# A change to a kernel

A Trainium2 kernel in raw Bass. Each change is traced through the code before it is run; then its result is given, and at the end why.

## The inputs

From the reference program:

~~~python
D_MODEL = 1024
BATCH = 1
SEQ = 512
DEPTH = 1
GRID_W = 64
CTX_LEN = 256
N_MIX_GROUPS = 4
D_GROUP = D_MODEL // N_MIX_GROUPS
D_MIX = N_MIX_GROUPS * D_GROUP
A_HEADS = 4
A_QK = 32
A_V = D_GROUP // A_HEADS
Q_BLOCK = 128
ROPE_BASE = 10000.0
B_HEADS = 4
B_DIM = D_GROUP // B_HEADS
WIN_R = 8
WIN_C = 16
POOL_SIZES = (2, 4, 8, 16)
POOL_CH = D_GROUP // len(POOL_SIZES)
HY_CH = D_GROUP
HY_ORDER = 2
HY_SHORT = 3
HY_BANDS = 16
HY_EMB = 1 + 2 * HY_BANDS
HY_HIDDEN = 64
HY_SIN_FREQ = 1.0
HY_MIN_DECAY = math.log(1e-2) / 1.5
HY_MAX_DECAY = math.log(1e-2) / 0.3
D_IN = 2 * A_HEADS * 2 * A_QK + A_HEADS * A_V + 3 * B_HEADS * B_DIM + D_GROUP + (HY_ORDER + 1) * HY_CH
N_EXPERTS = 16
N_EXPERT_GROUPS = 4
TOPK_GROUPS = 1
TOP_K = 2
D_EXPERT = 512
EPS = 1e-6
F32 = jnp.float32
ATTN_HEADS = 8
KV_HEADS = 2
Q_PER_KV = ATTN_HEADS // KV_HEADS
HEAD_DIM = 64
D_ATTN = ATTN_HEADS * HEAD_DIM
D_KV = KV_HEADS * HEAD_DIM
WINDOW = 128
BLOCK = 128
NUM_BUCKETS = 32
D_SSM = 512
def setup_inputs(seed=0):
    out = dict(first_inputs(seed))
    for name, value in second_inputs(seed + 1).items():
        if name != "x":
            out[name + "_2"] = value
    return out
def setup_inputs(seed=0):
    import zlib
    import numpy as np
    out = dict(_drawn_inputs(seed))
    spreads = {}
    factors = {'a_lambda': 8.0,
     'b_rpb': 8.0,
     'norm_gain_2': 8.0,
     'b_gate_2': 8.0,
     'attn_sink_2': 8.0,
     'rel_bias_table_2': 3.624,
     'ssm_a_re_2': 64.0,
     'ssm_a_im_2': 47.6,
     'ssm_log_dt_2': 49.744,
     'ssm_b_re_2': 64.0,
     'ssm_b_im_2': 64.0,
     'ssm_c_re_2': 64.0,
     'ssm_c_im_2': 64.0,
     'b_glu_2': 39.57}
    for name, (base, spread) in spreads.items():
        noise = np.random.default_rng([zlib.crc32(name.encode()), seed]).standard_normal(out[name].shape)
        drawn = base * np.exp(spread * noise) if base else spread * noise
        out[name] = jnp.asarray(drawn.astype(out[name].dtype))
    for name, factor in factors.items():
        out[name] = (out[name] * factor).astype(out[name].dtype)
    return out
~~~

## The kernel

This version passes the check below. Parts that the changes do not touch are left out, as marked.

~~~python
from contextlib import ExitStack
import math
import numpy as np
import concourse.bass as bass
from concourse import mybir
F32 = mybir.dt.float32
F32R = mybir.dt.float32r
ALU = mybir.AluOpType
ACT = mybir.ActivationFunctionType
AX_X = mybir.AxisListType.X
P = 128
D = 1024
KD = D // P
T = 512
C = 256
TC = T + C
QT = T // P
KT = TC // P
EPS = 1e-6
# ... lines 20 to 22 left out
HEADS = 4
# ... lines 24 to 33 left out
HY = 256
# ... lines 35 to 57 left out
ROW = {}
# ... lines 59 to 108 left out
        key = SECOND_CONV[turn[1]]
        return key, "act" if key[0] == "u_tr" else "dve"
    if kind == "s" and a == "g":
        turn = turn[0:2]
    return (a, *turn), ("dve" if kind == "o" else "act")
def units_of_block_one():
# ... lines 115 to 121 stand in the diff
    u += [(("hy", 2), "act"), ada(7), (("aq",), "act"), ada_tr(7), (("ak",), "act"), ada(8)]
    u += [(("aq_rot",), "dve"), (("ak_rot",), "dve"), ada_tr(8), (("ak_ctx",), "act")]
    u += [(("av", 0), "act"), ada(9), (("av", 1), "act"), (("bq",), "act"), ada_tr(9), ada(10), (("bk",), "act")]
# ... lines 125 to 142 left out
        for n, (key, engine) in enumerate(units):
# ... lines 144 to 157 left out
CH = 16
# ... lines 159 to 209 left out
def two_blocks(nc, xT_d, ctxT_d, slabs_d, vec_d, row_d, small_d, tab_d, bias_b_d, moe_d, g_bias_d, ssm_B_d,
# ... lines 211 to 213 left out
    with ExitStack() as ctx:
        twin = {}
        def sb(name, shape):
            start = nc.sbuf_base
            whole = ctx.enter_context(nc.sbuf_tensor(name, shape, F32))
            if name in ("hT", "ring", "arena"):
                twin[name] = nc.alloc_sbuf_tensor_at(name + "_r", shape, F32R, offset=start)
            return whole
# ... lines 222 to 224 left out
        xT = sb("xT", [P, KD, T])
        gsq, gain4, nst = sb("gsq", [P, KD]), sb("gain4", [P, KD]), sb("nst", [P, 2, QT])
        hT = sb("hT", [P, KD, TC])
        ring = sb("ring", [P, RING, SLAB])
        vec = sb("vec", [P, NVEC])
        row = sb("row", [P, ROW["f_b3"][0]])
        ident = sb("ident", [P, P])
        ones = sb("ones", [P, P])
# ... lines 233 to 238 stand in the diff
        fnorm = sb("fnorm", [P, 4])
        lam = sb("lam", [P, 8])
        stat = sb("stat", [P, 8, 8])
        tie_t = sb("tie_t", [P, 2, 4, 4])
        o_root = sb("o_root", [P, QT * HEADS])
        post = sb("post", [P, 2, 256])
        router_w = sb("router_w", [P, KD, EXPERTS])
        arena = sb("arena", [P, 26640 + 1056 + 512])
        mixT = hT[:, :, 0:T]
        hT_flat = hT[:].rearrange("p k t -> p (k t)")
        def region(start, shape):
            n = int(np.prod(shape))
            assert start + n <= arena.shape[1], (start, shape)
            names = "abcd"[:len(shape)]
            flat = arena[:, start:start + n]
            if len(shape) == 1:
                return flat
            return flat.rearrange(f"p ({' '.join(names)}) -> p {' '.join(names)}",
                                  **{c: s for c, s in zip(names, shape)})
        R_FWD, R_INV, R_KS, R_HY, R_QKV = 0, 4096, 8192, 12288, 12288 + 6160
# ... lines 259 to 261 left out
        filt = region(R_INV, [QT, 2, 2, HY])
        spec = region(R_KS, [QT, 2, 512])
        f_b3 = region(R_HY, [2, 2, HY])
        decay = region(R_HY + 1024, [QT, HY])
        z_emb = region(R_HY + 2048, [512])
        f_w = region(R_HY + 2560, [64 + 64 + 1024])[0:HY_HID]
# ... lines 268 to 273 stand in the diff
        hy_u = region(R_HY + 6 * (T + 2), [6, T])
        rope = region(R_INV, [2, T])
        rot = region(R_INV + 1024, [P])
# ... lines 277 to 279 left out
        k_a = region(R_QKV + 1024, [2, TC])
        v_a = region(R_QKV + 2560, [KT, 256])
        q_b = region(R_QKV + 4096, [2, T])
        k_b = region(R_QKV + 5120, [2, TC])
        v_b = region(R_QKV + 6656, [KT, 256])
        prob_a = hT[:, 0:4].rearrange("p (i c) t -> p i c t", i=2)
        probT_a = region(R_QKV, [TC])
# ... lines 287 to 400 left out
        def ringed(*shape):
            n = int(np.prod(shape))
            flat = ring[:, 0:2].rearrange("p a b -> p (a b)")[:, in_ring[0]:in_ring[0] + n]
# ... lines 404 to 469 left out
        def V(name, lo=0, hi=None):
            a, b = VEC[name]
            return vec[:, a + lo:(b if hi is None else a + hi)]
# ... lines 473 to 475 left out
        s_filled = sem("s_filled")
        s_act_read = sem("s_act_read")
        s_dve_read = sem("s_dve_read")
# ... lines 479 to 491 left out
        s_dve = sem("s_dve")
# ... lines 493 to 501 left out
        s_sq = sem("s_sq")
        s_hmul = sem("s_hmul")
# ... lines 504 to 510 left out
        s_lam = sem("s_lam")
        s_lam_e = sem("s_lam_e")
        s_mean = sem("s_mean")
# ... lines 514 to 551 left out
        s_gsq, s_diag = sem("s_gsq"), sem("s_diag")
# ... lines 553 to 593 left out
        def bank(key, half):
            return PS[:, 2 * U.slot(key) + half, :]
        def both(key):
            s = U.slot(key)
            return PS[:, 2 * s:2 * s + 2, :].rearrange("p a b -> p (a b)")
# ... lines 599 to 602 left out
        def read(eng, key):
            eng.wait_ge(s_act_read if U.by[key] == "act" else s_dve_read, U.released[key])
        def filled(eng, key):
            eng.wait_ge(s_filled, U.full(key))
# ... lines 607 to 618 left out
        def _(sp):
            sp.dma_start(vec[:], vec_d).then_inc(s_small, 16)
            sp.dma_start(row[:], row_d[:, 0:ROW["f_b3"][0]]).then_inc(s_small, 16)
            sp.dma_start(ident[:], small_d["ident"]).then_inc(s_small, 16)
# ... lines 623 to 646 left out
            sp.dma_start(arena[:, R_HY:R_HY + 1024], row_d[:, ROW["f_b3"][0]:]).then_inc(s_decay_in, 16)
# ... lines 648 to 652 left out
            sp.dma_start(xT[:], xT_d).then_inc(s_x, 16)
            sp.dma_start(hT[:, :, T:TC], ctxT_d).then_inc(s_x, 16)
            for n in range(4, 6):
                load(n)
# ... lines 657 to 663 stand in the diff
                load(n)
            sp.wait_ge(s_rope, 4)
            sp.dma_start(inv, tab_d["inv"]).then_inc(s_inv_in, 16)
# ... lines 667 to 671 left out
            def stack(to, of, parts):
                for h in range(2):
                    for c in range(2):
                        rows = slice(64 * h + 32 * c, 64 * h + 32 * c + 32)
                        for b in parts:
                            sp.dma_start(as_float(to[32 * b:32 * b + 32, 2 * h + c:2 * h + c + 5:4]),
                                         as_float(of[rows])).then_inc(s_stack, 16)
# ... lines 679 to 686 left out
            sp.dma_start(y_rows[P * EXPERTS:], tab_d["no_token"].broadcast_to([P * OVER_MAX, D])).then_inc(s_y_clear, 16)
# ... lines 688 to 738 left out
            last = expert_of(tiles - 1)
# ... lines 740 to 764 left out
            def direct_rows(q):
# ... lines 766 to 768 left out
                for s in range(STEP):
                    rows = slice(CH * s, CH * s + CH)
# ... lines 771 to 806 left out
            for k in range(KD):
                sp.wait_ge(s_final, k + 1)
                sp.dma_start(out_d[:, k], hT[:, k, 0:T]).then_inc(s_out, 16)
            sp.wait_ge(s_out, 16 * KD)
        @block.gpsimd
        def _(pool):
            nc.gpsimd.memset(ones[:], 1.0).then_inc(s_const, 1)
            nc.gpsimd.memset(silu_c, 0.0).then_inc(s_const, 1)
            pool.wait_ge(s_decay_in, 32)
            for t in range(QT):
                pool.wait_ge(s_filt_raw, t + 1)
# ... lines 818 to 824 stand in the diff
            nc.gpsimd.memset(pool_u[:, :, T + POOL_PAD:], 0.0).then_inc(s_pad, 1)
            pool.wait_ge(s_pad, 4)
            def load_bc(q):
                cols = slice(CH * GQ * q, CH * GQ * (q + 1))
# ... lines 829 to 831 left out
            for q in range(Q_SSM):
# ... lines 833 to 841 left out
                pool.dma_start(prep_at(q, "D"), prep_D.rearrange("p a b -> p (a b)")).then_inc(s_out_ed, 16)
# ... lines 843 to 852 left out
            for level, half in enumerate((1, 1, 2, 4)):
# ... lines 854 to 864 left out
                rows = slice(64 * half_of, 64 * half_of + 64)
                nc.gpsimd.tensor_tensor(pool_d[rows, group, :], dst[rows, group, POOL_PAD:POOL_PAD + T],
                                        pool_inv[rows, group, :], ALU.mult).then_inc(s_pool, 1)
# ... lines 868 to 939 left out
        def _(act):
            steps = [0]
            def then(ins):
                steps[0] += 1
                ins.then_inc(s_act, 1)
                act.wait_ge(s_act, steps[0])
            act.wait_ge(s_small, 64)
            act.wait_ge(s_const, 2)
            nc.scalar.activation(silu_c[:, :, 0], V("c"), ACT.Silu).then_inc(s_silu, 1)
            nc.scalar.activation(silu_c[:, :, 1], V("c_ctx"), ACT.Silu).then_inc(s_silu, 1)
            def ada_copy(j):
# ... lines 951 to 953 left out
                nc.scalar.activation(ada_row, bank(("ada", j), 0), ACT.Copy).then_inc(s_act_read, 1)
# ... lines 955 to 960 left out
            def root(job, x):
                act.wait_ge(s_mean, job)
                nc.scalar.activation(x, x, ACT.Sqrt).then_inc(s_root, 1)
            for t in range(QT):
# ... lines 965 to 967 left out
                nc.scalar.activation(filt[:, t], filt[:, t], ACT.Square).then_inc(s_filt_sq, 1)
            def spectrum(f):
                filled(act, ("spec", f))
                nc.scalar.activation(spec[:, f].rearrange("p a b -> p (a b)"), both(("spec", f)),
                                     ACT.Copy).then_inc(s_act_read, 1)
            act.wait_ge(s_x, 32)
            filled(act, ("f3", 3))
            act.wait_ge(s_filt_w, QT)
            for k in range(KD):
                if k % 4 == 0:
# ... lines 978 to 994 stand in the diff
            def two(key, n=512):
                s = U.slot(key)
                return PS[:, 2 * s:2 * s + 2, 0:n]
            nc.scalar.activation(ssm_p[:, 9], V("log_dt"), ACT.Exp).then_inc(s_ssm_e, 1)
            act.wait_ge(s_ssm_a, 1)
            nc.scalar.activation(ssm_p[:, 9], ssm_p[:, 0], ACT.Exp).then_inc(s_ssm_e, 1)
            nc.scalar.activation(ssm_p[:, 10], ssm_p[:, 0], ACT.Exp, scale=float(STEP)).then_inc(s_ssm_e, 1)
# ... lines 1002 to 1026 left out
            for c in range(6):
                nc.scalar.activation(hy_u[:, c], hy_raw[:, c, 1:T + 1], ACT.Identity, bias=V("short_b", c, c + 1),
                                     scale=V("short_w", 6 + c, 7 + c)).then_inc(s_conv0, 1)
# ... lines 1030 to 1034 left out
            nc.scalar.activation(rounded(q_hi_a), q_a, ACT.Copy).then_inc(s_qk_hi, 1)
# ... lines 1036 to 1078 left out
            for a in ("a", "b"):
                base = 0 if a == "a" else 2 * n
                for turn in turns(a, n):
                    key, reader = unit_of(a, turn)
                    i = turn[-1]
                    if turn[0] == "s":
# ... lines 1085 to 1089 left out
                        nc.scalar.activation(prob_a[:, i % 2, c] if a == "a" else prob_b[i % 2], both(key)[:, 0:TC], ACT.Exp,
                                             bias=stat[:, j % 8, 0:1], scale=1.0,
                                             accum_out=stat[:, j % 8, 1:2]).then_inc(s_act_read, 1)
                    elif turn[0] == "s_b":
# ... lines 1094 to 1097 left out
                        nc.scalar.activation(prob_b[turn[1]], both(key)[:, 0:TC], ACT.Exp, bias=stat[:, j % 8, 0:1], scale=1.0,
                                             accum_out=stat[:, j % 8, 1:2]).then_inc(s_act_read, 1)
                    elif turn[0] == "t":
# ... lines 1101 to 1105 left out
                        nc.scalar.activation(probT_a if a == "a" else probT_b, both(key)[:, 0:TC], ACT.Copy).then_inc(s_act_read, 1)
                        if a == "b":
                            during_b(i + 1)
                    elif turn[0] == "conv":
                        if key[0] == "u_tr":
                            copy_unit(key, hy_tm.rearrange("p a b -> p (a b)"), both(key))
# ... lines 1112 to 1114 left out
                    elif turn[0] == "pm":
                        filled(act, key)
                        for g in range(2):
                            ins = nc.scalar.activation(pooled[g], halves(bank(key, g)), ACT.Copy, scale=V("pool_scale", g, g + 1))
                        ins.then_inc(s_act_read, 1)
                    elif turn[0] == "ot_a":
                        filled(act, key)
                        nc.scalar.activation(mixT[:, 0:2], both(key).rearrange("p (a b) -> p a b", a=2),
                                             ACT.Copy).then_inc(s_act_read, 1)
# ... lines 1124 to 1130 stand in the diff
            for k in range(2, 4):
                mix_high(k)
            wo_high(1)
            wo_high(2)
            act.wait_ge(s_rt_w, 2)
            for out, scale in ((shift_diag, mod[:, 24:32, 0]), (gain_diag, gain2[:])):
                for k in range(KD):
                    ins = nc.scalar.activation(out[:, k], ident[:], ACT.Copy, scale=scale[:, k:k + 1])
                ins.then_inc(s_diags, 1)
            wo_high(3)
            copy_unit(("sr",), shift_rows, both(("sr",)))
            read(act, ("sr",))
            nc.scalar.activation(rounded(shift_hi_lo), shift_rows, ACT.Copy, scale=ada_sel[:, 0:1]).then_inc(s_shift, 1)
            copy_unit(("rc",), rt_const, bank(("rc",), 0)[:, 0:EXPERTS])
            wo_high(4)
            def moe_high(n, j, again=True):
# ... lines 1147 to 1149 left out
                for c in range(2):
                    cols = slice(2048 * c, 2048 * c + 2048)
                    nc.scalar.activation(rounded(moe_w_hi[n][:, cols]), ring[:, n, cols], ACT.Copy).then_inc(s_moe_hi[n], 1)
            for k in range(KD):
                act.wait_ge(s_x1, k + 1)
                nc.scalar.activation(sq_2[:, k], xT[:, k], ACT.Square).then_inc(s_sq, 1)
# ... lines 1156 to 1162 left out
            nc.scalar.activation(rt_sums[32:64], bank(("rs",), 0)[32:64], ACT.Sqrt, scale=1.0 / D,
                                 bias=eps_t[32:64]).then_inc(s_act_read, 1)
            read(act, ("rs",))
            for n in range(2):
                nc.scalar.activation(rounded(root_hi_lo[32 * n:32 * n + 32]), rt_sums[32:64], ACT.Copy).then_inc(s_shift, 1)
# ... lines 1168 to 1283 left out
            def gate_raw(n):
# ... lines 1285 to 1288 left out
                nc.scalar.activation(gate_stage[:, c], bank(key, 0), ACT.Identity,
                                     bias=V("b_gate", KD * c + m, KD * c + m + 1)).then_inc(s_act_read, 1)
# ... lines 1291 to 1328 left out
            for round_, turn in enumerate_rounds(n):
# ... lines 1330 to 1348 left out
                if turn[0] == "s":
# ... lines 1350 to 1354 left out
                    for c in range(2):
                        ins = nc.scalar.activation(g_prob[:, i % 2, c, 0:cols], bank(key, c)[:, 0:cols], ACT.Exp,
                                                   bias=st[:, c:c + 1], accum_out=st[:, 2 + c:3 + c])
# ... lines 1358 to 1373 left out
            for j in range(2):
                key = ("glu", j)
                filled(act, key)
                for c in range(2):
                    ins = nc.scalar.activation(glu_s[:, 2 * j + c], bank(key, c), ACT.Sigmoid,
                                               bias=V("b_glu", 2 * j + c, 2 * j + c + 1))
# ... lines 1380 to 1409 left out
            nc.scalar.activation(sum_rows, bank(("n5",), 0), ACT.Copy).then_inc(s_act_read, 1)
            filled(act, ("n5t",))
            nc.scalar.activation(nst[:, 0], bank(("n5t",), 0)[:, 0:2 * QT].rearrange("p (t n) -> p t n", n=2)[:, :, 0],
                                 ACT.Sqrt, scale=1.0 / D, bias=eps_n[:, 1:2]).then_inc(s_act_read, 1)
        @block.vector
        def _(dve):
            steps = [0]
            def then(ins):
                steps[0] += 1
                ins.then_inc(s_dve, 1)
                dve.wait_ge(s_dve, steps[0])
            dve.wait_ge(s_small, 64)
            for j in range(2):
# ... lines 1423 to 1428 left out
                nc.vector.tensor_scalar(arg, bank(key, 0)[0:64, :], V(name)[0:64], None,
                                        ALU.add).then_inc(s_dve_read, 1)
# ... lines 1431 to 1438 left out
            def ada(j):
# ... lines 1440 to 1442 left out
                nc.vector.tensor_tensor(mod[:, a:b], bank(key, 0)[:, 0:8].rearrange("p (a b) -> p a b", b=2),
                                        V("ada_b", a, b)[:, :, None].broadcast_to([P, b - a, 2]),
                                        ALU.add).then_inc(s_dve_read, 1)
            ada(0)
            dve.wait_ge(s_decay_in, 32)
            for t in range(QT):
                key = ("f3", t)
                filled(dve, key)
                nc.vector.tensor_tensor(filt[:, t].rearrange("p a b c -> p (a b c)"), both(key),
# ... lines 1452 to 1457 stand in the diff
            nc.vector.tensor_reduce(lam[:, 0:2], lp, AX_X, ALU.add).then_inc(s_lam, 1)
            for t in range(QT):
                dve.wait_ge(s_filt_w, t + 1)
                nc.vector.tensor_tensor(even_odd[:, 0, t], filt[:, t, :, 0], filt[:, t, :, 1],
                                        ALU.add).then_inc(s_eo, 1)
                nc.vector.tensor_tensor(even_odd[:, 1, t], filt[:, t, :, 0], filt[:, t, :, 1],
                                        ALU.subtract).then_inc(s_eo, 1)
                if t == 0:
                    dve.wait_ge(s_eo, 2)
                    then(nc.vector.tensor_copy(even_odd[0:1, 0, 0], filt[0:1, 0, :, 0]))
# ... lines 1468 to 1499 stand in the diff
            mag, r8 = pv(9), pv(10)
            ph = ssm_p[:, 11:13]
            ph_t = ssm_p[:, 13:15]
            def prep_params():
                dve.wait_ge(s_ssm_e, 1)
                then(nc.vector.tensor_tensor(are, V("a_re"), mag, ALU.mult))
                then(nc.vector.tensor_tensor(aim, V("a_im"), mag, ALU.mult))
                dve.sem_inc(s_ssm_a, 1)
# ... lines 1508 to 1515 left out
                dve.sem_inc(s_ssm_a, 1)
# ... lines 1517 to 1673 left out
            def spectrum(o, f):
                key = ("fwd", o, f)
                if f:
                    dve.wait_ge(s_spec, QT * o + f)
                filled(dve, key)
                u = bank(key, 0).rearrange("p (a b) -> p a b", a=2)
                cos_f = spec[:, f, 0, None, HY * o:HY * o + HY].broadcast_to([P, 2, HY])
                sin_f = spec[:, f, 1, None, HY * o:HY * o + HY].broadcast_to([P, 2, HY])
                nc.vector.tensor_tensor(hy_Y[:, f], u, cos_f, ALU.mult).then_inc(s_dve, 1)
                steps[0] += 1
                nc.vector.tensor_tensor(hy_B, u, sin_f, ALU.mult).then_inc(s_dve_read, 1)
                read(dve, key)
                dve.wait_ge(s_dve, steps[0])
                then(nc.vector.tensor_tensor(hy_Y[:, f, 0], hy_Y[:, f, 0], hy_B[:, 1], ALU.subtract))
                nc.vector.tensor_tensor(hy_Y[:, f, 1], hy_Y[:, f, 1], hy_B[:, 0], ALU.add).then_inc(s_spec, 1)
# ... lines 1689 to 1736 left out
            def output(a, i):
                qt, h = i // HEADS, i % HEADS
                key = (a, "o", i)
                if a == "a":
                    filled(dve, key)
                    nc.vector.tensor_scalar(o_a[:, qt, VD * h:VD * h + VD], bank(key, 0)[:, 0:VD],
                                            stat[:, 2 * i % 8, 3:4], None, ALU.mult).then_inc(s_dve_read, 1)
                else:
# ... lines 1745 to 1749 left out
                    then(nc.vector.reciprocal(stat[:, j, 3:4], stat[:, j, 1:2]))
                    filled(dve, key)
                    nc.vector.tensor_scalar(dst, bank(key, 0)[:, 0:VD], stat[:, j, 3:4], None,
                                            ALU.mult).then_inc(s_dve_read, 1)
            oh = o_a.rearrange("p a (b c) -> p (a b) c", b=HEADS)
            def mean_a():
                read(dve, ("a", "o", n - 1))
                then(nc.vector.tensor_tensor(o_a2, o_a, o_a, ALU.mult))
                then(nc.vector.tensor_reduce(o_root[:], o_a2.rearrange("p a (b c) -> p (a b) c", b=HEADS), AX_X, ALU.add))
# ... lines 1759 to 1765 stand in the diff
                elif piece == 10:
                    nc.vector.tensor_tensor(oh, oh, R("subln")[:, None, :].broadcast_to([P, QT * HEADS, VD]),
                                            ALU.mult).then_inc(s_o, 1)
# ... lines 1769 to 1962 left out
            dve.sem_inc(s_route, 1)
            key = ("list",)
            filled(dve, key)
            nc.vector.tensor_copy(tokens_i, bank(key, 0)[:, 0:LIST]).then_inc(s_dve_read, 1)
            read(dve, key)
            dve.sem_inc(s_list, 1)
# ... lines 1969 to 1974 left out
            dve.sem_inc(s_route, 1)
            tiles = dve.value_load(tiles_i[0:1, 0:1], min_val=0, max_val=OVER_MAX) + EXPERTS
            def gT_low(j):
                dve.wait_ge(s_moe_gT_hi, j + 1)
                flat = "p a b -> p (a b)"
                nc.vector.tensor_tensor(rounded(moe_gT_lo.rearrange(flat)), PS[:, 4, :], as_float(moe_gT_hi.rearrange(flat)),
                                        ALU.subtract).then_inc(s_moe_gT_lo, 1)
            def moe_tile(j, behind):
                dve.wait_ge(s_taken_hi, j + 1)
                flat = "p a b -> p (a b)"
                nc.vector.tensor_tensor(rounded(taken_lo.rearrange(flat)), PS[:, 2:4, :].rearrange(flat),
                                        as_float(taken_hi.rearrange(flat)), ALU.subtract).then_inc(s_taken_lo, 1)
# ... lines 1987 to 1996 left out
                if behind >= 1:
                    dve.wait_ge(s_moe_gtr, j)
# ... lines 1999 to 2009 stand in the diff
            with dve.Fori(2, tiles) as j:
                moe_tile(j, 2)
            for c in range(2):
                cols = slice(2048 * c, 2048 * c + 2048)
# ... lines 2014 to 2030 left out
            for j in range(4):
                key = ("y_tr", j)
                filled(dve, key)
                for c in range(2):
# ... lines 2035 to 2037 left out
                    if c:
                        ins.then_inc(s_dve_read, 1)
                        read(dve, key)
                        dve.sem_inc(s_x2, 1)
                    else:
                        ins.then_inc(s_x2, 1)
            def diagonal(n):
                nc.vector.tensor_tensor(diag[:, n], ident[:, None, :].broadcast_to([P, QT, P]),
                                        nst[:, n, :, None].broadcast_to([P, QT, P]), ALU.mult).then_inc(s_diag, 1)
# ... lines 2047 to 2050 left out
            dve.wait_ge(s_gsq, 3)
# ... lines 2052 to 2288 left out
        def _(pe):
            def start_unit(key):
                assert key == U.order[units_done[0]], (key, U.order[units_done[0]])
                units_done[0] += 1
                banks_free(pe, key)
            units_done = [0]
            def products(out, pairs, last=False):
                for n, (lhsT, rhs) in enumerate(pairs):
                    ins = nc.tensor.matmul(out, lhsT, rhs, start=(n == 0), stop=(n == len(pairs) - 1))
                if last:
                    ins.then_inc(s_filled, 1)
                return ins
            def ada(j):
# ... lines 2302 to 2312 left out
                ins.then_inc(s_filled, 1)
            def ada_tr(j):
# ... lines 2315 to 2319 left out
                ins.then_inc(s_filled, 1)
# ... lines 2321 to 2332 left out
            for t in range(QT):
                key = ("f3", t)
                start_unit(key)
                for o in range(2):
                    products(bank(key, o), [(f_small[:, 1, P * t:P * t + P], f_w[:, 128 + 512 * o:640 + 512 * o])],
                             last=(o == 1))
# ... lines 2339 to 2346 left out
            def spectra(f):
                key = ("spec", f)
                start_unit(key)
                for cs in range(2):
                    products(bank(key, cs), [(fwd[:, cs, t, P * f:P * f + P],
                                              even_odd[:, cs, t].rearrange("p a b -> p (a b)")) for t in range(QT)],
# ... lines 2353 to 2374 stand in the diff
            ada_tr(4)
            def chunk(w, col, ctx_cols, out, last, first_time=False):
                cols = slice(T, TC) if ctx_cols else slice(0, T)
                if first_time:
                    for k in range(KD):
                        pe.wait_ge(s_h, 2 * k + 2)
                        ins = nc.tensor.matmul(out, w[:, k, col:col + P], hT[:, k, cols], start=(k == 0),
                                               stop=(k == KD - 1))
                    return ins
                return products(out, [(w[:, k, col:col + P], hT[:, k, cols]) for k in range(KD)], last=last)
# ... lines 2385 to 2390 left out
            def tokens(name, w, col, parts=range(2)):
                for j in parts:
# ... lines 2393 to 2395 left out
                    for t in tiles:
                        products(both(key)[:, 256 * (t % 4):256 * (t % 4) + 256],
                                 [(hT[:, k, P * t:P * t + P], w[:, k, col:col + 256]) for k in range(KD)],
                                 last=(t == tiles[-1]))
# ... lines 2400 to 2464 left out
            def inverse(o, c):
                key = ("inv", o, c)
                start_unit(key)
                pe.wait_ge(s_spec, QT * (o + 1))
                products(bank(key, 0), [(hy_Y[:, f, cs, P * c:P * c + P], inv[:, cs, f])
                                        for cs in range(2) for f in range(QT)], last=True)
# ... lines 2471 to 2480 left out
            def scores(a, i, c):
# ... lines 2482 to 2491 left out
                for half, keys in enumerate((slice(0, T), slice(T, TC))):
# ... lines 2493 to 2495 left out
                    else:
                        rows = slice(64 * (h % 2), 64 * (h % 2) + 64)
# ... lines 2498 to 2592 left out
            flat = shift_diag.rearrange("p a b -> p (a b)")
# ... lines 2594 to 2696 left out
            for t in range(QT):
                pe.wait_ge(s_moe_sum, t + 1)
                for k in range(KD):
                    ins = nc.tensor.transpose(bank(("y_tr", k // 2), k % 2)[:, P * t:P * t + P],
                                              moe_y[:, t, P * k:P * k + P], ident[:])
                    if t == QT - 1 and k % 2:
                        ins.then_inc(s_filled, 1)
            start_unit(("n3",))
            pe.wait_ge(s_gsq, 1)
            for k in range(KD):
                pe.wait_ge(s_sq, 3 * KD + k + 1)
                for n, w in enumerate((gsq_32[:, k], ones[:, 0:32])):
                    rows = slice(64 * (k % 2) + 32 * n, 64 * (k % 2) + 32 * n + 32)
                    ins = nc.tensor.matmul(bank(("n3",), 0)[rows, :], w, sq[:, k, 0:T], start=(k < 2), stop=(k >= KD - 2))
            ins.then_inc(s_filled, 1)
            key = ("nt",)
            start_unit(key)
            read(pe, ("n3",))
            pe.wait_ge(s_gsq, 2)
            for t in range(QT):
# ... lines 2717 to 2723 stand in the diff
                pe.wait_ge(s_w_a_hi, WO_CHUNKS + 2)
                for k in range(KD):
                    pe.wait_ge(s_op_hi, MIX_PARTS + k + 1)
# ... lines 2727 to 2733 left out
                for k in range(KD):
                    pe.wait_ge(s_op_lo, MIX_PARTS + k + 1)
                    for c in range(2):
                        ins = nc.tensor.matmul(bank(key, c), rounded(in_hi[c][:, k]), rounded(hT[:, k, 0:T]),
                                               start=False, stop=(k == KD - 1))
                        if k == KD - 1:
                            ins.then_inc(s_filled if c else s_chunk_a, 1)
            def in2_unit(i):
                key = IN2_UNITS[i]
                start_unit(key)
                for c in range(2):
# ... lines 2745 to 2752 left out
                    ins.then_inc(s_filled if c else s_chunk_a, 1)
            first_in2(IN2_UNITS[0])
            for i in range(1, len(IN2_UNITS)):
                in2_unit(i)
                if IN2_UNITS[i] == ("u", 0):
# ... lines 2758 to 2762 left out
                    ins.then_inc(s_filled, 1)
# ... lines 2764 to 2771 left out
            def ssm_kern(q, j):
# ... lines 2773 to 2779 left out
                for a_ in range(2):
                    gp = 2 * j + a_
                    for side, cols in enumerate(sides):
                        terms = [(d, r) for d in ((1,), (0, 1), (0,))[side] for r in range(2)]
                        for m, (d, r) in enumerate(terms):
                            at = CH * STEP * d if side == 1 else CH
                            for g2 in range(2):
                                rows = slice(64 * g2, 64 * g2 + 64)
# ... lines 2788 to 2792 left out
            def ssm_sv(q):
# ... lines 2794 to 2798 left out
                for r in range(2):
                    for dg in range(2 * GQ):
                        for g2 in range(2):
                            rows = slice(64 * g2, 64 * g2 + 64)
# ... lines 2803 to 2805 left out
            def ssm_sy(q):
# ... lines 2807 to 2811 left out
                for gp in range(GQ):
# ... lines 2813 to 2816 left out
                    for d in range(2):
                        for r in range(2):
                            for g2 in range(2):
                                rows = slice(64 * g2, 64 * g2 + 64)
# ... lines 2821 to 2824 left out
            def three_passes(out, n, w, hi, lo, split=None):
                pe.wait_ge(s_w_lo, n + 1)
                last = w.shape[1] - 1
# ... lines 2828 to 2845 left out
            def g_scores(i):
# ... lines 2847 to 2853 left out
                for c in range(2):
                    rows = slice(64 * c, 64 * c + 64)
                    k = k_g[rows, 0 if kv == c else 1, P * w[0]:P * w[-1] + P]
                    products(bank(key, c)[:, 0:P * len(w)], [(q_g[rows, hp, P * nb:P * nb + P], k)], last=(c == 1))
            for round_, turn in enumerate_rounds(n):
# ... lines 2859 to 2876 left out
                else:
# ... lines 2878 to 2884 left out
                    ins.then_inc(s_filled, 1)
            def late(name, j):
# ... lines 2887 to 2891 left out
                for c in range(2):
                    n = N_GATE + 2 * LATE.index(key) + c
                    three_passes(bank(key, c), n, split_weights(n), hi, lo, split if j == c == 0 else None
                                 ).then_inc(s_filled if c else s_chunk, 1)
# ... lines 2896 to 2911 left out
            for k in range(KD):
                pe.wait_ge(s_sq, 4 * KD + k + 1)
                rows = slice(32 * (k % 4), 32 * (k % 4) + 32)
                ins = nc.tensor.matmul(bank(("n5",), 0)[rows, :], ones[:, 0:32], sq2[:, k], start=(k < 4), stop=(k >= KD - 4))
            ins.then_inc(s_filled, 1)
            key = ("n5t",)
            start_unit(key)
            read(pe, ("n5",))
            for t in range(QT):
# ... lines 2921 to 2927 stand in the diff
    inv_freq = 10000.0 ** (-np.arange(QKD // 4, dtype=np.float32) / np.float32(QKD // 4))
    ang = np.concatenate([(t // GRID_W).astype(np.float32)[:, None] * inv_freq,
# ... lines 2930 to 3016 left out
def rows_of(a):
    parts = {"lambda": a["a_lambda"], "subln": a["a_subln_g"], "router_b": a["router_b"], "sink": a["attn_sink_2"],
             "f_b3": a["hy_f_b3"]}
    flat = np.concatenate([parts[k].reshape(-1) for k in ROW])
# ... lines 3021 to 3026 left out
    key = np.arange(GRID_W)
# ... lines 3028 to 3079 left out
~~~

## The check

Each version is built for the chip and then run in the instruction-level simulator with its race detector on. The run must end, and the outputs must be finite and agree with the reference within bounds. A version can fail by a data race, a semaphore race, a deadlock, NaN or inf, wrong values, a read of memory that it has not written, or a refusal by the build. The simulator fills memory that was never written with NaN and refuses most reads of bytes that still belong to an earlier tile.

## Change 1, to the kernel above

~~~diff
--- before.py
+++ after.py
@@ -115,7 +115,8 @@
     u = [(("f", 0), "dve"), (("ada", 0), "act"), (("f", 1), "dve"), (("ada", 1), "act"), (("ada_tr", 0), "dve")]
     u += [(("f3", t), "dve") for t in range(QT)]
     u += [(("ada", 2), "act"), (("ada_tr", 1), "dve"), (("ada", 3), "act"), (("ada_tr", 2), "dve"), (("ada_tr", 3), "dve")]
-    u += [(("spec", 0), "act"), (("spec", 1), "act"), (("norm_f",), "dve"), (("n1",), "dve")]
+    u += [(("spec", 0), "act"), (("spec", 1), "act"), (("n1",), "act"), (("nf",), "act")]
+    u += [(("n1t",), "act"), (("nft",), "dve"), (("n1d",), "dve")]
     ada, ada_tr = (lambda j: (("ada", j), "act")), (lambda j: (("ada_tr", j), "dve"))
     u += [ada(4), (("spec", 2), "act"), (("spec", 3), "act"), ada_tr(4)]
     u += [(("pool",), "act"), ada(5), (("hy", 0), "act"), ada_tr(5), ada(6), (("hy", 1), "act"), ada_tr(6)]
@@ -233,6 +234,7 @@
         mod = sb("mod", [P, 48, 2])
         ada_sel = sb("ada_sel", [P, 2])
         of_pairs, of_all, eps_n = (lambda x: (x[:, 0:2], x[:, 2:4], x[:, 4:6]))(sb("of_rows", [P, 6]))
+        root_1 = sb("root_1", [P, KT])
         gain1 = sb("gain1", [P, 8, 2])
         gain2 = sb("gain2", [P, 8])
         rstd = sb("rstd", [P, TC])
@@ -268,6 +270,7 @@
         f_small = region(R_HY + 3712, [2, T])[0:HY_HID]
         even_odd = region(R_QKV, [2, QT, 2, HY])
         sq = region(R_HY, [KD, TC])
+        nf_rows, diag_1 = region(R_HY, [2, 2, HY]), region(R_HY + 1024, [KT, P])
         hy_raw = region(R_HY, [6, T + 2])
         hy_tm = region(R_HY, [QT, HY])
         hy_Y = region(R_HY + 1024, [QT, 2, HY])
@@ -657,7 +660,7 @@
             sp.dma_start(tie_t[:], tab_d["tie"]).then_inc(s_tie_in, 16)
             sp.dma_start(router_w[:], small_d["router_w"]).then_inc(s_router_in, 16)
             load(6)
-            filled(sp, ("norm_f",))
+            filled(sp, ("nf",))
             sp.dma_start(rope, tab_d["rope"]).then_inc(s_rope_in, 16)
             sp.dma_start(rot, tab_d["rot"]).then_inc(s_rope_in, 16)
             for n in range(7, 13):
@@ -818,7 +821,7 @@
                 nc.gpsimd.tensor_tensor(filt[:, t], filt[:, t],
                                         decay[:, t, None, None, :].broadcast_to([P, 2, 2, HY]),
                                         ALU.mult).then_inc(s_filt_w, 1)
-            filled(pool, ("n1",))
+            filled(pool, ("n1d",))
             nc.gpsimd.memset(hy_raw[:, :, 0:1], 0.0).then_inc(s_pad, 1)
             nc.gpsimd.memset(hy_raw[:, :, T + 1:T + 2], 0.0).then_inc(s_pad, 1)
             nc.gpsimd.memset(pool_u[:, :, 0:POOL_PAD], 0.0).then_inc(s_pad, 1)
@@ -978,17 +981,24 @@
                     spectrum(k // 4)
                 nc.scalar.activation(sq[:, k, 0:T], xT[:, k], ACT.Square).then_inc(s_sq, 1)
                 nc.scalar.activation(sq[:, k, T:TC], hT[:, k, T:TC], ACT.Square).then_inc(s_sq, 1)
+            filled(act, ("n1",))
+            nc.scalar.activation(rstd[:], both(("n1",))[:, 0:TC], ACT.Copy).then_inc(s_act_read, 1)
+            filled(act, ("nf",))
+            nc.scalar.activation(nf_rows.rearrange("p a b c -> p (a b c)"), both(("nf",)), ACT.Copy).then_inc(s_act_read, 1)
+            act.wait_ge(s_lam, 1)
+            filled(act, ("n1t",))
+            nc.scalar.activation(root_1[:], bank(("n1t",), 0)[:, 0:2 * KT].rearrange("p (t n) -> p t n", n=2)[:, :, 0],
+                                 ACT.Sqrt, scale=1.0 / D, bias=eps_n[:, 1:2]).then_inc(s_act_read, 1)
             root(1, fnorm[:])
-            root(2, rstd[:])
             ada_copy(4)
-            for f in range(2, QT):
-                spectrum(f)
+            spectrum(2)
             for k in range(KD):
                 act.wait_ge(s_hmul, 2 * k + 2)
                 nc.scalar.activation(hT[:, k, 0:T], hT[:, k, 0:T], ACT.Identity,
                                      bias=mod[:, k, 0:1]).then_inc(s_h, 1)
                 nc.scalar.activation(hT[:, k, T:TC], hT[:, k, T:TC], ACT.Identity,
                                      bias=mod[:, k, 1:2]).then_inc(s_h, 1)
+            spectrum(3)
             def copy_unit(key, dst, src, scale=1.0):
                 filled(act, key)
                 nc.scalar.activation(dst, src, ACT.Copy, scale=scale).then_inc(s_act_read, 1)
@@ -1124,7 +1134,7 @@
                     elif turn[0] == "ot":
                         out_tr(a, i)
                 if a == "a":
-                    root(3, o_root[:])
+                    root(2, o_root[:])
                 else:
                     out_tr(a, QT - 1)
             read(act, ("b", "ot", QT - 1))
@@ -1452,6 +1462,11 @@
                                         f_b3.rearrange("p a b c -> p (a b c)"), ALU.add).then_inc(s_dve_read, 1)
                 read(dve, key)
                 dve.sem_inc(s_filt_raw, 1)
+            then(nc.vector.tensor_tensor(of_pairs, ident[:, 0:P // 2:32], ident[:, P // 2:P:32], ALU.add))
+            then(nc.vector.tensor_tensor(of_all[:, 0:1], of_pairs[:, 0:1], of_pairs[:, 1:2], ALU.add))
+            then(nc.vector.memset(of_all[:, 1:2], 0.0))
+            then(nc.vector.memset(eps_n[:, 0:1], EPS * EPS))
+            then(nc.vector.memset(eps_n[:, 1:2], EPS))
             lv = R("lambda").rearrange("p (a b c) -> p a b c", a=2, b=2)
             lp = stat[:].rearrange("p a b -> p (a b)").rearrange("p (a c) -> p a c", a=2)
             then(nc.vector.tensor_tensor(lp, lv[:, :, 0], lv[:, :, 1], ALU.mult))
@@ -1468,32 +1483,36 @@
                     nc.vector.tensor_copy(even_odd[0:1, 1, 0], filt[0:1, 0, :, 0]).then_inc(s_eo_fixed, 1)
             for j in range(1, 4):
                 ada(j)
-            key = ("norm_f",)
+            then(nc.vector.scalar_tensor_tensor(out=gain1[:], in0=mod[:, 8:16], scalar=1.0,
+                                                in1=V("norm1_g")[:, :, None].broadcast_to([P, 8, 2]),
+                                                op0=ALU.add, op1=ALU.mult))
+            read(dve, ("n1t",))
+            then(nc.vector.reciprocal(root_1[:], root_1[:]))
+            nc.vector.tensor_tensor(diag_1, ident[:, None, :].broadcast_to([P, KT, P]),
+                                    root_1[:, :, None].broadcast_to([P, KT, P]), ALU.mult).then_inc(s_diag, 1)
+            key = ("nft",)
             filled(dve, key)
             nc.vector.tensor_scalar(fnorm[:], bank(key, 0)[:, 0:8:2], EPS, None, ALU.add).then_inc(s_dve_read, 1)
             read(dve, key)
             dve.sem_inc(s_mean, 1)
-            then(nc.vector.scalar_tensor_tensor(out=gain1[:], in0=mod[:, 8:16], scalar=1.0,
-                                                in1=V("norm1_g")[:, :, None].broadcast_to([P, 8, 2]),
-                                                op0=ALU.add, op1=ALU.mult))
-            def norm(key, n):
-                filled(dve, key)
-                nc.vector.tensor_scalar(rstd[:, 0:n], both(key)[:, 0:n], 1.0 / D, EPS, ALU.mult,
-                                        ALU.add).then_inc(s_dve_read, 1)
-                read(dve, key)
-                dve.sem_inc(s_mean, 1)
             def inverse(job, x):
                 dve.wait_ge(s_root, job)
                 then(nc.vector.reciprocal(x, x))
-            norm(("n1",), TC)
+            key = ("n1d",)
+            filled(dve, key)
+            for k in range(KD):
+                nc.vector.scalar_tensor_tensor(out=hT[:, k, 0:T], in0=xT[:, k], scalar=gain1[:, k, 0:1],
+                                               in1=bank(key, 0), op0=ALU.mult, op1=ALU.mult).then_inc(s_hmul, 1)
+                ins = nc.vector.scalar_tensor_tensor(out=hT[:, k, T:TC], in0=hT[:, k, T:TC], scalar=gain1[:, k, 1:2],
+                                                     in1=bank(key, 1)[:, 0:C], op0=ALU.mult, op1=ALU.mult)
+                if k < KD - 1:
+                    ins.then_inc(s_hmul, 1)
+                else:
+                    ins.then_inc(s_dve_read, 1)
+                    read(dve, key)
+                    dve.sem_inc(s_hmul, 1)
             inverse(1, fnorm[:])
             then(nc.vector.tensor_scalar(fnorm[:], fnorm[:], 2.0 / FREQ, None, ALU.mult))
-            inverse(2, rstd[:])
-            for k in range(KD):
-                nc.vector.scalar_tensor_tensor(out=hT[:, k, 0:T], in0=xT[:, k], scalar=gain1[:, k, 0:1],
-                                               in1=rstd[:, 0:T], op0=ALU.mult, op1=ALU.mult).then_inc(s_hmul, 1)
-                nc.vector.scalar_tensor_tensor(out=hT[:, k, T:TC], in0=hT[:, k, T:TC], scalar=gain1[:, k, 1:2],
-                                               in1=rstd[:, T:TC], op0=ALU.mult, op1=ALU.mult).then_inc(s_hmul, 1)
             def pv(n):
                 return ssm_p[:, n]
             are, aim, turns, cosv, sinv, cr, ci, t0, t1 = (pv(n) for n in range(9))
@@ -1759,7 +1778,7 @@
                 nc.vector.tensor_scalar(o_root[:], o_root[:], 1.0 / VD, EPS, ALU.mult, ALU.add).then_inc(s_mean, 1)
             def norm_a(piece):
                 if piece == 4:
-                    inverse(3, o_root[:])
+                    inverse(2, o_root[:])
                     then(nc.vector.tensor_scalar(o_root[:], o_root[:], 1.0 - LAM_INIT, None, ALU.mult))
                 elif piece == 9:
                     then(nc.vector.tensor_tensor(oh, oh, o_root[:, :, None].broadcast_to([P, QT * HEADS, VD]), ALU.mult))
@@ -1999,11 +2018,7 @@
                 nc.vector.tensor_tensor(moe_g, moe_s, PS[:, 1, :], ALU.mult).then_inc(s_moe_g, 1)
             then(nc.vector.tensor_tensor(gsq[:], V("final_g"), V("final_g"), ALU.mult))
             nc.vector.tensor_scalar(gsq_32, gsq[:, :, None].broadcast_to([P, KD, 32]), EPS, None, ALU.add).then_inc(s_gsq, 1)
-            then(nc.vector.tensor_tensor(of_pairs, ident[:, 0:P // 2:32], ident[:, P // 2:P:32], ALU.add))
-            then(nc.vector.tensor_tensor(of_all[:, 0:1], of_pairs[:, 0:1], of_pairs[:, 1:2], ALU.add))
-            then(nc.vector.memset(of_all[:, 1:2], 0.0))
-            then(nc.vector.memset(eps_n[:, 0:1], EPS * EPS))
-            nc.vector.memset(eps_n[:, 1:2], EPS).then_inc(s_gsq, 1)
+            dve.sem_inc(s_gsq, 1)
             nc.vector.tensor_tensor(gain4[:], V("final_g"), V("norm_gain"), ALU.mult).then_inc(s_gsq, 1)
             moe_tile(0, 0)
             moe_tile(1, 1)
@@ -2353,22 +2368,42 @@
                              last=(cs == 1))
             spectra(0)
             spectra(1)
-            key = ("norm_f",)
+            key = ("n1",)
             start_unit(key)
             pe.wait_ge(s_const, 1)
+            for k in range(KD):
+                pe.wait_ge(s_sq, 2 * k + 2)
+                rows = slice(32 * (k % 4), 32 * (k % 4) + 32)
+                nc.tensor.matmul(bank(key, 0)[rows, :], ones[:, 0:32], sq[:, k, 0:T], start=(k < 4), stop=(k >= KD - 4))
+                ins = nc.tensor.matmul(bank(key, 1)[rows, 0:C], ones[:, 0:32], sq[:, k, T:TC], start=(k < 4), stop=(k >= KD - 4))
+            ins.then_inc(s_filled, 1)
+            key = ("nf",)
+            start_unit(key)
             pe.wait_ge(s_filt_sq, QT)
+            for o in range(2):
+                for t in range(QT):
+                    ins = nc.tensor.matmul(bank(key, o)[32 * t:32 * t + 32, :], ones[:, 0:32],
+                                           filt[:, t, o].rearrange("p a b -> p (a b)"), start=True, stop=True)
+            ins.then_inc(s_filled, 1)
+            key = ("n1t",)
+            start_unit(key)
+            pe.wait_ge(s_lam, 1)
+            read(pe, ("n1",))
+            for t in range(KT):
+                products(bank(key, 0)[:, 2 * t:2 * t + 2], [(rstd[:, P * t:P * t + P], of_all)], last=(t == KT - 1))
+            key = ("nft",)
+            start_unit(key)
+            read(pe, ("nf",))
             for j in range(4):
                 o, c = j // 2, j % 2
-                products(bank(key, 0)[:, 2 * j:2 * j + 2],
-                         [(filt[:, t, o, d, P * c:P * c + P], ones[:, 0:2]) for t in range(QT) for d in range(2)],
+                products(bank(key, 0)[:, 2 * j:2 * j + 2], [(nf_rows[:, o, d, P * c:P * c + P], of_all) for d in range(2)],
                          last=(j == 3))
-            key = ("n1",)
+            key = ("n1d",)
             start_unit(key)
-            for k in range(KD):
-                pe.wait_ge(s_sq, 2 * k + 2)
-                nc.tensor.matmul(bank(key, 0), ones[:], sq[:, k, 0:T], start=(k == 0), stop=(k == KD - 1))
-                ins = nc.tensor.matmul(bank(key, 1)[:, 0:C], ones[:], sq[:, k, T:TC], start=(k == 0), stop=(k == KD - 1))
-            ins.then_inc(s_filled, 1)
+            pe.wait_ge(s_diag, 1)
+            flat = diag_1.rearrange("p a b -> p (a b)")
+            products(bank(key, 0), [(ones[:], flat[:, 0:T])])
+            products(bank(key, 1)[:, 0:C], [(ones[:], flat[:, T:TC])], last=True)
             ada(4)
             spectra(2)
             spectra(3)
@@ -2717,7 +2752,7 @@
                 products(bank(key, 0)[:, 2 * t:2 * t + 2], [(sum_rows[:, P * t:P * t + P], of_pairs)], last=(t == QT - 1))
             for n, key in enumerate((("n4",), ("nx",))):
                 start_unit(key)
-                pe.wait_ge(s_diag, n + 1)
+                pe.wait_ge(s_diag, n + 2)
                 products(bank(key, 0), [(ones[:], diag[:, n].rearrange("p a b -> p (a b)"))], last=True)
             def first_in2(key):
                 start_unit(key)
@@ -2921,7 +2956,7 @@
                 products(bank(key, 0)[:, 2 * t:2 * t + 2], [(sum_rows[:, P * t:P * t + P], of_all)], last=(t == QT - 1))
             key = ("n5d",)
             start_unit(key)
-            pe.wait_ge(s_diag, 3)
+            pe.wait_ge(s_diag, 4)
             products(bank(key, 0), [(ones[:], diag[:, 0].rearrange("p a b -> p (a b)"))], last=True)
 def shape_tables():
     t = np.arange(T)
~~~

### Trace

1. The hunks, in order.
 - Unit list: `norm_f`, `n1` (both DVE) become `n1`, `nf`, `n1t` (ACT) and `nft`, `n1d` (DVE), a net of three units.
 - `root_1` [P, 6] is added, 24 bytes per partition.
 - `nf_rows` is 1024 words at R_HY. `diag_1` is 768 words at R_HY+1024. Both lie over `sq`.
 - SP waits for `nf` before the rope loads, and Pool waits for `n1d` before its memsets.
 - ACT gains three PSUM evacuations. `root(2, rstd)` goes, and `spectrum(3)` moves behind the `hT` loop.
 - `o_root` becomes job 2 of `s_mean` and `s_root`.
 - DVE builds `of_all` and `eps_n` before `s_lam`, then `diag_1`, and the `hT` products read `n1d` from PSUM.
 - The late constant block becomes `dve.sem_inc(s_gsq, 1)`.
 - PE gets the five units. Later `s_diag` thresholds rise by one.

2. Unit order on each engine.
 - PE starts spec0, spec1, n1, nf, n1t, nft, n1d, ada4, spec2, spec3, ada_tr4, as listed.
 - ACT reads spec0, spec1, n1, nf, n1t, ada4, spec2, spec3.
 - DVE reads ada_tr1 to 3, nft, n1d, then ada_tr4.
 - Both match the list, so the cumulative `released` counts fit.

3. Can the slots deadlock? The banks are 2*slot+half, and PSUM has eight, so there are four slots. The allocator is left out; rotation is the natural reading.
 - n1t then needs spec0 freed, nft needs spec1, n1d needs n1, and ada4 needs nf.
 - spec2 needs n1t, spec3 needs nft, and ada_tr4 needs n1d.
 - n1, nf and n1t are freed by ACT before `root(1, fnorm[:])`. That root waits for DVE after nft, and DVE's nft waits for ACT's reads of nf and n1t and for PE.
 - spec3 may sit filled while ACT does the `hT` loop. That loop needs `s_hmul` up to 16, which depends on n1d alone, and n1d precedes spec3. No cycle forms.

4. n1 in numbers. For k=0, rows 0:32 start; for k=3, rows 96:128 start; for k=4, rows 0:32 accumulate; for k=7, rows 96:128 stop.
 - `start=(k < 4)` clears only the written quadrant of that bank, as the Trainium skill's PSUM page states, so the four groups do not clear one another.
 - All 128 rows of columns 0:768 are written before `rstd` is copied from `both(("n1",))[:, 0:TC]`.

5. Are the selected sums right? `ident[:, 0:64:32] + ident[:, 64:128:32]` marks rows 0 and 64, and rows 32 and 96. `of_all[:,0]` then marks 0, 32, 64 and 96, one row per quadrant, and column 1 is zero.
 - n1t gives [128,2] per token tile: t=0 in columns 0:2, t=5 in 10:12. The root reads the first column of each pair.
 - sqrt(sum/D + EPS), reciprocal, diagonal, then `ones` times the diagonal gives 1/rms on every partition.
 - Columns 0:512 land in bank 0 and 512:768 in bank 1, one bank per matmul. The values match the old formula.

6. The filter norm. `both(nf)` is o*512 + d*256 + channel, the layout of `nf_rows`. Row 32t holds tile t.
 - nft sums d=0,1 for j=0..3 into columns 0, 2, 4, 6, and DVE reads `[:, 0:8:2]`. The old sum over t and d is kept.
 - Each group closes before the next start in that bank.

7. Who wrote `of_all` and `eps_n` before use? Each write is in `then(...)`, and the reduction carrying `s_lam` follows them on DVE. PE and ACT both have `wait_ge(s_lam, 1)`. `ident` is covered by `dve.wait_ge(s_small, 64)`.

8. Overlays. `nf_rows` lands on `sq[:,0]` and part of `sq[:,1]`; ACT has waited for n1 filled, so PE is finished with them. The earlier `f_b3` readers are behind `s_filt_w` QT.
 - `diag_1` lands on `sq[:,1]` and `sq[:,2]`. DVE has `read(dve, ("n1t",))`, which follows PE's n1.
 - Pool's `hy_raw` memsets wait for n1d, after PE's reads of both new regions.
 - The rope loads overwrite `filt`; nf is its last PE reader, and `filled(sp, ("nf",))` covers that.

9. Operands of the `hT` products: one SBUF tensor, one PSUM tensor and an SBUF pointer scalar. Only one tensor input is PSUM, which VectorE permits. `gain1` was finished inside `then`.
 - `s_hmul`: k=0 gives 2, k=6 gives 14, k=7 gives 15 from the first product. The last goes to `s_dve_read`, then `read`, then `sem_inc` for 16. ACT's final wait is 2*7+2=16.

10. Counters.
 - `s_mean` and `s_root`: fnorm 1, o_root 2, with `root(2, ...)` and `inverse(2, ...)` agreeing.
 - `s_diag`: diag_1 is 1, n4 and nx are 2 and 3, n5d is 4. The waits are n+2 and 4.

11. Does `dve.sem_inc(s_gsq, 1)` break an order? `gsq_32` carries the first increment by completion. The new increment follows it with no wait.
 - By the Trainium skill's PSUM page, a sequencer-only increment waits for dispatch of earlier engine work, not completion. The new one may therefore be first, and `s_gsq >= 1` alone no longer proves `gsq_32` written. The removed `then` calls used to give that wait.
 - PE's `wait_ge(s_gsq, 1)` comes after `wait_ge(s_moe_sum, t + 1)` for t=0..3. The sums follow every MoE tile.
 - The DVE tile work is issued after `gsq_32` on a strict FIFO, and `moe_tile` waits repeatedly on other engines' results of its own increments. If the sums depend on it, both `s_gsq` increments precede PE's wait.
 - The lines that increment `s_moe_sum` are left out, but the MoE result has to pass through DVE's `moe_g`. That path orders `gsq_32` before PE, so neither its data nor the threshold is exposed. DVE's own wait is for 3, all increments.
 - The early constants needed by later waits for 2 were completed long before. The increment is fragile, yet closed by this path unless the detector objects to increment order alone.

12. The three extra units shift later slots under rotation, while MoE code names `PS[:, 1]`, `PS[:, 2:4]` and `PS[:, 4]` directly. The handover waits are left out, so no fault is established. The 24 bytes of growth are negligible.

13. Weighing: arithmetic, overlays, unit order and counters close. The riskiest new access is PE's read of `gsq_32` behind the bare `sem_inc`. `pe.wait_ge(s_moe_sum, t + 1)` closes it through the MoE chain. The alternative is a semaphore race there, with the slot shift behind it. The forecast is a pass with moderate confidence.

Verdict before the run: it passes the check (chance of passing: 64 in 100).

### Result

The version failed with a data race.

~~~text
RaceCondition: Single-core race (core 0)
READ(mod) without proper synchronization with prior op WRITE(mod) which is DVE instruction #36, but this READ is only synchronized with DVE instructions through #27.
Prior Instruction I-2066 : DVE TensorTensor wait:S[s_filled]>=13 out=[dt.float32@mod_set+16:[[96, 128], [1, 8]]] in=[dt.float32@PS_set:[[4096, 128], [1, 8]], dt.float32@vec_set+8:[[256, 128], [1, 4], [0, 2]]] op=AluOpType.add  update:S[s_dve_read]++1
Current Instruction I-2069 : DVE TensorScalarPtr out=[dt.float32@gain1_set:[[16, 128], [1, 16]]] in=[dt.float32@mod_set+16:[[96, 128], [1, 16]], 1, dt.float32@vec_set+48:[[256, 128], [1, 8], [0, 2]]] op0=AluOpType.add reverse0=False op1=AluOpType.mult reverse1=False apply_transpose=False is_tensor_scalar_addr=False is_scalar_tensor_tensor=True is_tensor_tensor_scan=False negate_second_output=False  update:S[s_dve]++1
~~~

## Trying a fix

The prior line waits for `s_filled` >= 13. In the list `("ada_tr", 2)` is unit 13, so this is `ada(2)` writing eight words from `mod_set+16`, `mod[:, 8:12]`. The current line, `gain1`, reads `mod[:, 8:16]` with DVE covered only through #27, while that write is #36. Formerly `read(dve, ("norm_f",))` stood between them; the change moved `gain1` directly behind `ada(3)`, whose write is exposed too. VectorE issue order does not make a written operand visible. A wait for `("ada_tr", 3)` counts both increments and keeps `gain1` early. Step 11 saw the sister slip: `dve.sem_inc(s_gsq, 1)` lost the waits that put it behind `gsq_32`, so `s_gsq >= 1` alone no longer proves `gsq_32` written. A wait for 1 first puts it behind `gsq_32` again.

~~~diff
--- before.py
+++ after.py
@@ -1484,4 +1484,5 @@
             for j in range(1, 4):
                 ada(j)
+            read(dve, ("ada_tr", 3))
             then(nc.vector.scalar_tensor_tensor(out=gain1[:], in0=mod[:, 8:16], scalar=1.0,
                                                 in1=V("norm1_g")[:, :, None].broadcast_to([P, 8, 2]),
@@ -2019,4 +2020,5 @@
             then(nc.vector.tensor_tensor(gsq[:], V("final_g"), V("final_g"), ALU.mult))
             nc.vector.tensor_scalar(gsq_32, gsq[:, :, None].broadcast_to([P, KD, 32]), EPS, None, ALU.add).then_inc(s_gsq, 1)
+            dve.wait_ge(s_gsq, 1)
             dve.sem_inc(s_gsq, 1)
             nc.vector.tensor_tensor(gain4[:], V("final_g"), V("norm_gain"), ALU.mult).then_inc(s_gsq, 1)
~~~

`read` now waits for the `s_dve_read` increments of `ada(1)` to `ada(3)`, all issued earlier on DVE, so `gain1` sees all of `mod[:, 8:16]` and no cycle arises. The `s_gsq` wait is met by `gsq_32` alone, and the total stays 3. No count or space changes. What remains is a later fault that the first one hid, above all the three-unit slot shift near the MoE code with its fixed `PS` banks; a pass is more likely than not. Chance of passing: 78 in 100.

The patched version passed the check.

The run confirms that `read(dve, ("ada_tr", 3))` cures the reported race; the patched version was not run on a chip. `gain1` keeps its early place, and DVE only waits there for its own `mod` writes. The added `dve.wait_ge(s_gsq, 1)` restores the order between `gsq_32` and the bare increment, but the pass does not prove that the check needed it. Whether it was needed rests on the `s_moe_sum` path of step 11, and the lines that increment `s_moe_sum` are left out.

## Why change 1 failed

The rule that decides the case is that program order and the DRAIN after every DVE op do not by themselves make a same-engine read-after-write on VectorE safe; the Trainium skill's VectorE page says so. Before the change, `read(dve, key)` for `norm_f` stood in front of the `gain1` op and waited for the full `s_dve_read` count. On a chip `ada(3)`'s columns, written by the immediately preceding DVE op, can be read stale; for the reported pair `ada(3)` intervenes, which the page measured as enough.

The trace in hindsight. Step 9 said "`gain1` was finished inside `then`". That covers the result of the op, not its input `mod`; nobody asked what wait stood between `ada(3)` and the moved op. Step 1 did not list the move at all, and step 2 counted the `ada_tr` units without following their writes.

The printed code gave the warning: no printed line between the `ada(j)` calls and `gain1` waits on `s_dve_read`. Lines 1440 to 1442 of `ada` are left out; for `ada(2)` the message shows a wait on `s_filled`, which counts PE's work and not DVE's writes of `mod`. `then` waits on `s_dve` after its instruction, so it does not make `gain1` wait for its inputs. The next `read(dve, ("n1t",))` comes too late, and it waits on `s_act_read`.

Step 13 named PE's read of `gsq_32` as the riskiest new access and forecast a pass; the weighing does not mention the read of `mod` that failed. Step 11's suspicion about `dve.sem_inc(s_gsq, 1)` did not cause this failure. The patched version puts a wait before that line, so its pass does not show whether the bare increment would have been reported. The slot shift in step 12 is also in the patched version, which passed.

To carry over. When an op moves up past a wait on its own Vector queue, list the producers of each of its inputs and find the wait that now covers each one. A wait that comes after the moved op does not guard that op's inputs.
